# A change to a kernel

A Trainium2 kernel in raw Bass. Each change is traced through the code before it is run; then its result is given, and at the end why.

## The inputs

From the reference program:

~~~python
D_MODEL = 1024
BATCH = 1
SEQ = 256
DEPTH = 1
CTX_LEN = 256
GRID_W = 64
D_FOURIER = D_MODEL // 2
FOURIER_GROUPS = 4
FOURIER_GROUP_DIM = D_FOURIER // FOURIER_GROUPS
D_REC = D_MODEL - D_FOURIER
REC_HEADS = 4
REC_HEAD_DIM = D_REC // REC_HEADS
CHUNK = 64
SUB_CHUNK = 16
N_EXPERTS = 16
EC_CAPACITY_FACTOR = 2
D_EXPERT = 2816
NORM_EPS = 1e-6
D_IN = D_FOURIER + 5 * D_REC
N_ADA = 6
HEAD_DIM = 64
N_ATTN_HEADS = (D_MODEL // 2) // HEAD_DIM
ATTN_WIDTH = N_ATTN_HEADS * HEAD_DIM
MOBA_BLOCK = 256
MOBA_TOPK = 3
Q_CHUNK = 128
SGU_WIDTH = D_MODEL // 2
N_SGU_GROUPS = 8
SGU_GROUP_DIM = SGU_WIDTH // N_SGU_GROUPS
SGU_CHUNK = 128
D_FF = 4 * D_MODEL
N_MOD = 6
IN_WIDTH = 3 * ATTN_WIDTH + 2 * SGU_WIDTH + 2 * D_MODEL
EPS = 1e-6
_first_inputs = second_inputs
_narrow_inputs = second_inputs
DEPTH_3 = 2
N_ATT_HEADS = 8
ATT_WIDTH = N_ATT_HEADS * HEAD_DIM
N_CONV_GROUPS = 8
CONV_WIDTH = 512
MIX_WIDTH = ATT_WIDTH + CONV_WIDTH
IN_COLS = 4 * ATT_WIDTH + 4 * CONV_WIDTH
def setup_inputs(seed=0):
    out = dict(first_inputs(seed))
    for name, value in second_inputs(seed + 1).items():
        if name != "x":
            out[name + "_2"] = value
    for name, value in third_inputs(seed + 2).items():
        if name != "x":
            out[name + "_3"] = value
    return out
def setup_inputs(seed=0):
    import zlib
    import numpy as np
    out = dict(_drawn_inputs(seed))
    spreads = {}
    factors = {'ctx': 2.885,
     'c_ctx': 3.389,
     'g_mix': 4.074,
     'lb_logits': 3.625,
     'g_rec': 7.449,
     'g_ffn': 3.747,
     'b_ada_3': 8.0,
     'pre_norm_g_3': 7.95,
     'rel_bias_3': 8.0,
     'post_norm_g_3': 8.0}
    for name, (base, spread) in spreads.items():
        noise = np.random.default_rng([zlib.crc32(name.encode()), seed]).standard_normal(out[name].shape)
        drawn = base * np.exp(spread * noise) if base else spread * noise
        out[name] = jnp.asarray(drawn.astype(out[name].dtype))
    for name, factor in factors.items():
        out[name] = (out[name] * factor).astype(out[name].dtype)
    return out
~~~

## The kernel

This version passes the check below. Parts that the changes do not touch are left out, as marked.

~~~python
from contextlib import ExitStack
import numpy as np
import concourse.bass as bass
from concourse import mybir
F32 = mybir.dt.float32
F32R = mybir.dt.float32r
I32 = mybir.dt.int32
ALU = mybir.AluOpType
ACT = mybir.ActivationFunctionType
AX_X = mybir.AxisListType.X
P = 128
T = 256
NT = T // P
D = 1024
KD = D // P
EPS = 1e-6
HEADS = 4
EXPERTS = 16
SLOTS = 2 * T // EXPERTS
F_EXP = 2816
CG = 4
FJ = F_EXP // CG
FC = F_EXP // P
# ... lines 24 to 27 left out
WCOL = 384
UNIT = KD * WCOL
RING = 4
HI = 4
ADA_PASS = 3072
ADA_J = ADA_PASS // CG
EXP_UNITS = 24
LEVELS = 8
# ... lines 36 to 46 left out
CCOL = {}
_at = 0
for _n, _k in CONSTS:
    CCOL[_n] = (_at, _k)
    _at += _k
NCONST = _at
def constants():
    out = np.zeros((P, NCONST), np.float32)
    def put(name, a):
        at, k = CCOL[name]
        out[:, at:at + k] = np.asarray(a).reshape(P, k)
    i = np.arange(P)
    t = np.arange(T)
    put("ident", np.eye(P))
    put("ones", np.ones((P, P)))
    ang = 2 * np.pi * (np.outer(i, i) % P) / P
    put("dft_feat", np.concatenate([np.cos(ang), np.sin(ang)], 1))
# ... lines 64 to 67 left out
    put("causal", np.where(t[None, :] <= t[:, None], 0.0, NEG).reshape(NT, P, T).transpose(1, 0, 2))
    put("tri", (i[:, None] <= i[None, :]).astype(np.float32))
    put("slots", np.broadcast_to(np.arange(1, SLOTS + 1), (P, SLOTS)))
    lv = np.zeros((P, LEVELS, P))
    for n in range(LEVELS - 1):
# ... lines 73 to 75 left out
    lv[:, LEVELS - 1] = np.eye(P)
    put("levels", lv)
    off = np.arange(-(T - 1), T)
    n = np.abs(off)
    large = 8 + (np.log(np.maximum(n, 1).astype(np.float32) / np.float32(8)) / np.float32(np.log(128.0))
                 * np.float32(8)).astype(np.int32)
    bucket = np.where(off > 0, 16, 0) + np.where(n < 8, n, np.minimum(large, 15))
    count = sum(((n <= w // 2) & (n % d == 0)).astype(int) for w, d in ((128, 1), (512, 4), (2048, 16)))
    offsets = np.zeros((33, 512), np.float32)
# ... lines 85 to 96 stand in the diff
TAIL = 1
PAIRS = ATT // 2
IN3_ORDER = (0, 1, 2, 3, 4, 5, 6, 8, 9, 7, 10)
OUT3_ORDER = (0, 1, 2, 4, 5, 6, 7, 3)
UCOL = T + 2
class Plan:
    def __init__(self):
        self.n = 0
        self.ready = {}
        self.fill = [0] * SLOTS_ALL
        self.last = [None] * SLOTS_ALL
        self.before = {}
        self.where = {}
        self.used = {}
        self.counts = {"unit_used": 0, "ada_used": 0}
        self.turn = 0
# ... lines 113 to 115 left out
    def unit(self, dmas=1, by="unit_used", at=None):
        u = self.n
        self.n += 1
        if at is None:
            at = CYCLE[self.turn % RING]
            self.turn += 1
        self.where[u], self.before[u], self.last[at] = at, self.last[at], u
        self.fill[at] += 16 * dmas
        self.ready[u] = self.fill[at]
        self.counts[by] += 1
        self.used[u] = by, self.counts[by]
        return u
# ... lines 128 to 139 left out
    def dense(self, cols, kinds, turned=(), after=lambda i: None, flips=(), spare=(), order=None, pieces_of=None):
# ... lines 141 to 149 left out
        for n, k, inside in [pieces[i] for i in order or range(len(pieces))]:
# ... lines 151 to 166 left out
            if len(units) == 1:
                for it, bank in zip(items[1:], spare):
# ... lines 169 to 185 left out
def build(nc, inp, scratch, out):
    plan = Plan()
    ada = [[plan.unit() for _ in range(KD)]]
    ada.append([])
    def ada_after(i):
        if i < KD:
            ada[1].append(plan.unit())
    in1 = plan.dense(3072, lambda n: ["lat", "ctx"] if 8 <= n < 20 else ["lat"], [(8, 12)], ada_after)
# ... lines 194 to 203 stand in the diff
    for c0 in range(0, D, WCOL):
        w = min(WCOL, D - c0)
        u = plan.unit(2)
        ns = range(c0 // P, (c0 + w) // P)
        proj2.append(dict(u=u, c0=c0, w=w, items=[
            plan.block(u, n == ns[-1] and s == 1, n=n, col=n * P - c0, src=s) for s in (0, 1) for n in ns]))
    out2 = plan.dense(D, lambda n: ["merged"])
    ff1 = plan.dense(FF, lambda n: ["lat"], spare=(6, 7))
    ff2 = []
    for c0 in range(0, D, WCOL):
        w = min(WCOL, D - c0)
        us = []
        for _ in range(FF // D):
            us.append(plan.unit())
            if len(ada[5]) < KD:
                ada[5].append(plan.unit())
        ns = range(c0 // P, (c0 + w) // P)
        at = []
        for u in us:
            at.append([])
            for n in ns:
                if u == us[-1]:
                    it = plan.block(u, n == ns[-1], n=n, col=n * P - c0)
                    at[-1].append((it, plan.split(u, n * P - c0, w, it["done"])))
                else:
                    at[-1].append((None, plan.split(u, n * P - c0, w, plan.step(u, n == ns[-1]))))
        ff2.append(dict(us=us, c0=c0, w=w, at=at, items=[it for it, _ in at[-1]]))
    in3, out3 = [], []
    for _ in range(LAYERS3):
        in3.append(plan.dense(FF, lambda n: ["lat"], flips=[(FLIP_AT, "v")], spare=(6, 7), order=IN3_ORDER))
        out3.append(plan.dense(D, lambda n: ["cat"]))
    starts = {"in1": in1[0]["items"][0]["s"], "out1": out1[0]["items"][0]["s"], "in2": in2[0]["items"][0]["s"],
              "out2": out2[0]["items"][0]["s"], "ff1": ff1[0]["items"][0]["s"], "end": len(plan.splits)}
    ctx = ExitStack()
    with ctx:
        sems = {}
        def S(name):
            if name not in sems:
                sems[name] = ctx.enter_context(nc.semaphore(name))
            return sems[name]
        w_ready = [S(f"w_ready{i}") for i in range(SLOTS_ALL)]
        def sb(name, shape, dt=F32):
# ... lines 246 to 249 left out
        with nc.sbuf_tensor("w_hi_raw", [P, HI * KD * P], F32) as w_raw_t:
            w_raw = w_raw_t[:]
# ... lines 252 to 254 left out
        const = sb("const", [P, NCONST])
# ... lines 256 to 260 left out
        rs = sb("rs", [P, HEADS * T])
# ... lines 262 to 265 left out
        tail = sb("tail", [P, 776 + 1024])
# ... lines 267 to 278 left out
        ps = ctx.enter_context(nc.psum_tensor("ps", [P, 8, 512], F32))
        def ar(at, *shape):
            n = 1
            for s in shape:
                n *= s
            a = arena[:, at:at + n]
            if len(shape) == 2:
                a = a.rearrange("p (a b) -> p a b", a=shape[0])
            if len(shape) == 3:
                a = a.rearrange("p (a b c) -> p a b c", a=shape[0], b=shape[1])
            return a
        def C(name):
            at, k = CCOL[name]
            return const[:, at:at + k]
        ident, ones = C("ident"), C("ones")
        def V(name, n=0, k=1):
            return vec[:, VCOL[name] + n:VCOL[name] + n + k]
        K1 = 1024
        SQ = ar(0, KD, T)
# ... lines 298 to 305 left out
        U = ar(18 * K1, HEADS, T)
        Q = ar(19 * K1, HEADS, T)
        VT = ar(20 * K1, NT, 512)
        VC = ar(21 * K1, NT, 512)
        SG = ar(22 * K1, HEADS, T)
# ... lines 311 to 314 left out
        DFT = ar(2 * K1, NT, HEADS, T)
        QG = ar(0, 8, T)
        AT = ar(6 * K1, NT, HEADS, T)
        KT = ar(8 * K1, NT, 8, P)
        S0 = ar(14 * K1, 8, P)
        ROOTS = ar(0, NT * HEADS, P)
# ... lines 321 to 341 stand in the diff
        RELB = ar(22 * K1 + 512, ATT, P // ATT)
        OFFS = ar(25 * K1 + 512, 512)
# ... lines 344 to 350 stand in the diff
        UA = ar(9 * K1, 4, T)
        VS = ar(10 * K1, NT, 512)
        GA = ar(11 * K1, KD, T)
        GB = ar(13 * K1, KD, T)
# ... lines 355 to 383 left out
        R = rs[:, 0:UCOL]
        R_FIRST = rs[:, 512:512 + T]
        SUM2 = rs[:, 768:768 + T]
# ... lines 387 to 389 left out
        def slot(u, *shape, of=None):
            n = 1
            for s in shape:
                n *= s
            a = SLOT[plan.where[u]][:, 0:n] if of is None else of[:, plan.where[u], 0:n]
            if len(shape) == 2:
                return a.rearrange("p (a b) -> p a b", a=shape[0])
# ... lines 397 to 408 stand in the diff
            def load(u, dst, src):
                if plan.before[u] is not None:
                    name, n = plan.used[plan.before[u]]
                    sp.wait_ge(S(name), n)
                sp.dma_start(dst, src).then_inc(w_ready[plan.where[u]], 16)
            def load_ada(p, which=range(KD)):
                w, h = [(inp["w_ada"][0], 0), (inp["w_ada"][0], 1), (inp["w_ada_2"][0], 0),
                        (inp["w_ada_2"][0], 1), (inp["w_ada_3"][0], 0), (inp["w_ada_3"][1], 0)][p]
                for kc in which:
                    u = ada[p][kc]
                    load(u, slot(u, ADA_PASS), w[kc * P:(kc + 1) * P, h * ADA_PASS:(h + 1) * ADA_PASS])
# ... lines 420 to 424 left out
            sp.dma_start(X[:], inp["xT"]).then_inc(S("x_in"), 16)
            sp.dma_start(vec[:], inp["vec"]).then_inc(S("vec_in"), 16)
            sp.dma_start(const[:, 0:2 * P], inp["const"][:, 0:2 * P]).then_inc(S("small_in"), 16)
            sp.dma_start(CTX, inp["ctxT"]).then_inc(S("x_in"), 16)
            sp.dma_start(REL[0:33, :], inp["rel"]).then_inc(S("rel_in"), 16)
            sp.dma_start(OFFS[0:33, :], inp["offsets"]).then_inc(S("rel_in"), 16)
            load_ada(0)
            def after_in1(i):
                if i < KD:
                    load_ada(1, [i])
                if i == 2:
                    sp.dma_start(const[:, 2 * P:], inp["const"][:, 2 * P:]).then_inc(S("const_in"), 16)
                    sp.dma_start(WF, inp["w_fourier"][0].rearrange("g c d -> c g d")).then_inc(S("late_in"), 16)
                    sp.dma_start(WR[:], inp["w_router"][0].rearrange("(k p) e -> p k e", p=P)).then_inc(S("late_in"), 16)
            load_dense(in1, inp["w_in"][0], after_in1)
            for p in (2, 3):
                load_ada(p)
            load_dense(out1, inp["w_out"][0])
# ... lines 443 to 445 left out
            def load_expert(i):
                e, k = divmod(i, EXP_UNITS)
                if k < 16:
                    load(exp0 + i, slot(exp0 + i, F_EXP), (gate if k < 8 else up)[e, :, k % 8, :])
                else:
                    c0 = 3 * (k - 16)
                    c1 = min(c0 + 3, FC)
                    load(exp0 + i, slot(exp0 + i, (c1 - c0) * D), down[e, :, c0 * D:c1 * D])
# ... lines 454 to 471 stand in the diff
            sp.wait_ge(S(used_by[0]), used_by[1])
            view = inp["w_in_2"][0].rearrange("(k p) n -> p k n", p=P)
            for it in first["items"]:
                c = it["col"]
                sp.dma_start(slot(first["u"], KD, first["w"])[:, :, c:c + P],
                             view[:, :, first["c0"] + c:first["c0"] + c + P]).then_inc(S(plan.splits[it["s"]]["landed"]), 16)
# ... lines 478 to 486 left out
            v = inp["w_ff2_2"][0].rearrange("(b k p) n -> b p k n", b=FF // D, p=P)
            for i, g in enumerate(ff2):
                for b, u in enumerate(g["us"]):
                    load(u, slot(u, KD, g["w"]), v[b, :, :, g["c0"]:g["c0"] + g["w"]])
                    load_ada(5, range(KD)[4 * i + b:4 * i + b + 1])
# ... lines 492 to 494 left out
            for c in range(0, KD, 2):
                sp.wait_ge(S("x_final"), c + 2)
                sp.dma_start(out[:, c:c + 2, :], X[:, c:c + 2, :]).then_inc(S("stored"), 16)
            sp.wait_ge(S("stored"), 16 * KD // 2)
        @block.tensor
        def _(pe):
            def unit_ready(u):
                pe.wait_ge(w_ready[plan.where[u]], plan.ready[u])
            def count(ins, name):
                ins.then_inc(S(name), 1)
            def ada_unit(p, kc):
                u = ada[p][kc]
                unit_ready(u)
                if kc == 0 and p > 0:
                    pe.wait_ge(S("rows_out"), p)
                for i in range(2):
                    for j in range(CG):
                        at = ADA_J * j + ADA_J // 2 * i
                        m = pe.matmul(ps[32 * j:32 * j + 32, 6 + i, 0:ADA_J // 2], conds[:, kc, :],
                                      slot(u, ADA_PASS)[:, at:at + ADA_J // 2], start=(kc == 0),
                                      stop=(kc == KD - 1), skip_group_check=True)
                count(m, "unit_used")
            def turn(p):
                pe.wait_ge(S("rows_out"), p + 1)
                if p > 0:
                    pe.wait_ge(S("mod_ready"), p)
# ... lines 521 to 610 left out
            def raised_dense(units, two):
                def each(k, i):
# ... lines 613 to 640 left out
            pe.wait_ge(S("mod_ready"), 1)
# ... lines 642 to 649 left out
            def fill(k):
                for _ in range(k):
                    if todo:
                        p, kc = todo.pop(0)
# ... lines 654 to 684 left out
            for n in range(LEVELS):
                if n >= 1:
                    pe.wait_ge(S("qk_ready"), n)
                    pe.wait_ge(S("level_out"), n)
                base = 2 * ((n + 1) % 2)
                if n < LEVELS - 1:
                    mm = 1 << n
                    for t in range(NT):
                        for h in range(HEADS):
# ... lines 694 to 699 left out
                else:
                    for h in range(HEADS):
# ... lines 702 to 705 left out
                count(m, "level")
                if 2 <= n < 6:
# ... lines 708 to 711 left out
                    for g in range(4):
                        m = pe.transpose(ps[:, 5, P * g:P * g + P],
                                         KGC[:, 4 * (i % 2) + g, P * (i // 2):P * (i // 2) + P], ident)
                    count(m, "kt")
                if n >= 6:
# ... lines 717 to 724 left out
                    count(m, "s0")
                fill(2 if n < LEVELS - 1 else 0)
            pe.wait_ge(S("level_out"), LEVELS + 1)
            pe.wait_ge(S("s0_out"), 2)
            for h in range(HEADS):
                for t in range(NT):
# ... lines 731 to 750 stand in the diff
                for t in range(NT):
                    m = pe.matmul(ps[:, 4 + t, 0:16], H[:, k, P * t:P * t + P], WR[:, k, :],
                                  start=(k == 0), stop=(k == KD - 1))
            count(m, "logits")
            for t in range(NT):
                for k in range(KD):
                    m = pe.transpose(ps[:, 2 * t + k // 4, P * (k % 4):P * (k % 4) + P], H[:, k, P * t:P * t + P], ident)
            count(m, "h_turned")
            pe.wait_ge(S("aff"), 1)
# ... lines 760 to 766 stand in the diff
                m = pe.transpose(ps[:, 5, 16 * t:16 * t + 16], POS[0:16, P * t:P * t + P], ident[0:16, 0:16])
            count(m, "pos_turned")
            ada_unit(4, 6)
            pe.wait_ge(S("sel"), 1)
            pe.wait_ge(S("h_tok"), 4)
            for c in range(KD):
                for t in range(NT):
                    m = pe.matmul(ps[:, 3, SLOTS * c:SLOTS * c + SLOTS], HTOK[:, t, P * c:P * c + P], SEL[:, t, 0, :],
# ... lines 775 to 810 stand in the diff
                    s = plan.where[exp0 + k]
                    pe.wait_ge(w_ready[s], e * (16 * EXP_UNITS // SLOTS_ALL) + plan.ready[exp0 + k])
                    for i in range(2):
                        for j in range(CG):
                            at = FJ * j + FJ // 2 * i
                            m = pe.matmul(ps[32 * j:32 * j + 32, 2 * (k // 8) + i, 0:FJ // 2], XCUR[:, k % 8, :],
                                          SLOT[s][:, at:at + FJ // 2], start=(k % 8 == 0), stop=(k % 8 == 7),
                                          skip_group_check=True)
                    count(m, "unit_used")
                    each(k)
                pe.wait_ge(S("hid_t"), e + 1)
                pe.wait_ge(S("acc_done"), e + 1)
                for k in range(16, EXP_UNITS):
                    s = plan.where[exp0 + k]
                    pe.wait_ge(w_ready[s], e * (16 * EXP_UNITS // SLOTS_ALL) + plan.ready[exp0 + k])
                    c0 = 3 * (k - 16)
                    for c in range(c0, min(c0 + 3, FC)):
                        for j in range(CG):
                            at = D * (c - c0) + T * j
# ... lines 830 to 835 stand in the diff
                    for j in range(CG):
                        m = pe.matmul(ps[:, 4 + j, T * i:T * i + T], YE[32 * j:32 * j + 32, P * i:P * i + P],
                                      PGCUR[32 * j:32 * j + 32, :], start=True, stop=True)
# ... lines 839 to 846 stand in the diff
                for _ in range(QKV):
                    next(rest)
                def scores(c):
                    n = heads_done[0] + 2 * c
# ... lines 851 to 858 left out
                    count(m, "scores")
                def turn_probs(h):
# ... lines 861 to 864 left out
                    for kt in range(NT):
                        for t in range(NT):
                            m = pe.transpose(ps[:, 6, T * kt + P * t:T * kt + P * t + P],
                                             SC[:, n % 2, T * t + P * kt:T * t + P * kt + P], ident)
                    count(m, "pt")
                def values(c):
# ... lines 871 to 876 left out
                    for kt in range(NT):
                        for i in range(2):
                            m = pe.matmul(ps[64 * i:64 * i + 64, 7, 0:T], VA[:, kt, P * c + 64 * i:P * c + 64 * i + 64],
                                          PT[:, i, T * kt:T * kt + T], start=(kt == 0), stop=(kt == 1),
                                          skip_group_check=True)
                    count(m, "ao")
# ... lines 883 to 946 left out
        def _(act):
            made = {}
            def link(ins, name):
                made[name] = made.get(name, 0) + 1
                ins.then_inc(S(name), 1)
                act.wait_ge(S(name), made[name])
            def mark(ins, name):
                made[name] = made.get(name, 0) + 1
                ins.then_inc(S(name), 1)
# ... lines 956 to 962 left out
            def high_parts(end, group_end="end"):
                while split_next[0] < min(end, starts[group_end]):
# ... lines 965 to 968 left out
                    else:
                        act.wait_ge(w_ready[plan.where[c["u"]]], plan.ready[c["u"]])
                    if s >= HI:
                        act.wait_ge(S(plan.splits[s - HI]["done"][0]), plan.splits[s - HI]["done"][1])
# ... lines 973 to 985 left out
            def evacuate_scaled(it, dst, func=ACT.Identity, scale=1.0):
# ... lines 987 to 989 left out
                at = T if scale == 1.0 else T + 1
# ... lines 991 to 1042 left out
            def bias_row(h):
                r = P // ATT
                act.dma_start(scratch[h:h + 1, 0:P * 512].rearrange("a (r c j) -> (a r) c j", r=r, j=512)[:, :, 0:511],
                              BROW[r * h:r * h + r, 0:511].unsqueeze(1).broadcast_to([r, ATT, 511])).then_inc(S("bias_stored"), 16)
# ... lines 1047 to 1069 left out
            act.wait_ge(S("dft_feat"), 1)
            mark(act.activation(ar(2 * K1, 4, 512), ps[:, 0:4, :], ACT.Copy), "dft_out")
            act.wait_ge(S("dft_tok"), 1)
            mark(act.activation(Z, ps[:, 0:4, 0:T], ACT.Copy), "z_out")
            act.wait_ge(S("fourier"), 1)
            mark(act.activation(CAT[:, 0:HEADS, :], ps[:, 0:4, 0:T], ACT.Copy), "fourier_out")
            for i in range(4):
                act.wait_ge(S("kt"), i + 1)
                k = 4 * (i % 2)
                mark(act.activation(KT[:, i // 2, k:k + 4, :], ps[:, 5, :].rearrange("p (g d) -> p g d", g=4),
                                    ACT.Copy), "kt_out")
                if i == 0:
                    rows_out(2)
            for i in range(2):
                act.wait_ge(S("s0"), i + 1)
                mark(act.activation(S0[:, 4 * i:4 * i + 4, :], ps[:, 5, :].rearrange("p (g d) -> p g d", g=4),
                                    ACT.Copy), "s0_out")
# ... lines 1087 to 1089 left out
            high_parts(starts["out1"] + 3)
            act.preload_act_table(ACT.Sqrt)
            act.wait_ge(S("o_mean"), 1)
            mark(act.activation(rs[:, 0:NT * HEADS], rs[:, 0:NT * HEADS], ACT.Sqrt), "o_rooted")
            for g in out1:
                for it in g["items"]:
                    high_parts(it["s"] + HI, group[0])
                    act.wait_ge(S("evacuated"), it["b"] + 1)
                    mark(act.activation(SQ[:, it["n"], :], X[:, it["n"], :], ACT.Square), "x_squared")
# ... lines 1099 to 1101 left out
            for t in range(NT):
                mark(act.activation(AFF[:, t, :], AFF[:, t, :], ACT.Exp, bias=small[:, 40 + t:41 + t],
                                    accum_out=small[:, 42 + t:43 + t]), "aff_exp")
            act.wait_ge(S("h_turned"), 1)
            for t in range(NT):
                for i in range(2):
                    mark(act.activation(HTOK[:, t, 512 * i:512 * i + 512], ps[:, 2 * t + i, :], ACT.Copy), "h_tok")
# ... lines 1109 to 1132 stand in the diff
            result(EXPERTS - 1)
            high_parts(starts["in2"] + 3)
            for c in range(KD):
                raise_x(S_IN2, c, "x_new", c + 1)
            act.preload_act_table(ACT.Sqrt)
# ... lines 1138 to 1141 left out
            def flip_out(it):
                act.wait_ge(S(it["done"][0]), it["done"][1])
                mark(act.activation({"v": VA, "vs": VS}[it["flip"]][:, it["t"], :], ps[:, it["bank"], :], ACT.Copy),
# ... lines 1145 to 1175 left out
            def softmax_exp(rest, units, between=lambda h: None):
# ... lines 1177 to 1195 left out
                for c in range(PAIRS):
                    more = c + 1 < PAIRS
# ... lines 1198 to 1234 left out
            for t in range(NT):
                at = T - 1 - P * t
# ... lines 1237 to 1285 left out
        def _(dve):
            made = {}
            def link(ins, name="dve_step"):
                made[name] = made.get(name, 0) + 1
                ins.then_inc(S(name), 1)
                dve.wait_ge(S(name), made[name])
            def waits(name, n):
                dve.wait_ge(S(name), n)
# ... lines 1294 to 1297 left out
            def low_parts(end, group_end=None):
                while split_next[0] < min(end, starts[group_end or group[0]]):
                    s = split_next[0]
                    c = plan.splits[s]
                    at = slice(c["col"], c["col"] + P)
# ... lines 1303 to 1366 left out
            def mark(ins, name):
                made[name] = made.get(name, 0) + 1
                ins.then_inc(S(name), 1)
# ... lines 1370 to 1485 left out
            def level_out(n, level):
                waits("level", n + 1)
                base = 2 * (n % 2)
                if level < LEVELS:
                    mask = C("levels")[:, P * level:P * level + P].bitcast(I32)
                    for t in range(NT):
                        link(dve.copy_predicated(AT[:, t, :, P * t:P * t + P],
                                                 mask.unsqueeze(1).broadcast_to([P, HEADS, P]),
                                                 ps[:, base + t, :].rearrange("p (h x) -> p h x", h=HEADS)),
                             "dve_step" if t == 0 else "level_out")
                else:
                    for d in range(2):
                        link(dve.tensor_copy(AT[:, d, :, P * (1 - d):P * (1 - d) + P],
                                             ps[:, base + d, :].rearrange("p (h x) -> p h x", h=HEADS)),
# ... lines 1500 to 1502 left out
            for n in range(LEVELS):
                level_out(n, LEVELS - 1 if n == 0 else n - 1)
                waits("level", n + 2)
# ... lines 1506 to 1510 left out
                for a, side in ((KG, 0), (QG, 1)) if n < LEVELS - 1 else ((QG, 1),):
                    for d in range(2):
# ... lines 1513 to 1515 left out
                        link(tt(v, v, tot.unsqueeze(2).broadcast_to([P, 2 * nb, m]), ALU.mult),
                             "qk_ready" if a is QG and d == 1 else "dve_step")
                if n < LEVELS - 1:
# ... lines 1519 to 1521 left out
                if n in (5, 7):
                    mod_in(n // 2)
            level_out(LEVELS, LEVELS)
            waits("fourier_out", 1)
# ... lines 1526 to 1535 stand in the diff
            waits("o_rooted", 1)
            link(dve.reciprocal(root, root))
            full = [P, NT * HEADS, P]
            link(tt(ROOTS, ident.unsqueeze(1).broadcast_to(full), root.unsqueeze(2).broadcast_to(full), ALU.mult),
# ... lines 1540 to 1546 stand in the diff
            residual(out1, mod[:, 0, 16:24])
            rms(X, V("g_ffn", 0, 8), mod[:, 1, 8:16])
            waits("logits", 1)
            waits("modulated", 3 * KD)
            link(dve.tensor_copy(AFF, ps[:, 4:6, 0:16]), "logits_read")
            link(dve.tensor_reduce(small[:, 38:40], AFF, AX_X, ALU.max))
# ... lines 1553 to 1556 left out
            for t in range(NT):
                link(ts(AFF[:, t, :], AFF[:, t, :], small[:, 38 + t:39 + t], None, ALU.mult),
                     "dve_step" if t == 0 else "aff")
            waits("aff_turned", 1)
            work, mask, pos, one = WORK[0:16, :], MASK[0:16, :], POS[0:16, :], ONE[0:16, :]
            link(dve.tensor_copy(work, ps[0:16, 5, 0:T]))
            for _ in range(SLOTS // 8):
# ... lines 1564 to 1567 left out
            link(tt(pos, pos, mask, ALU.mult), "pos")
            waits("pos_turned", 1)
            link(dve.tensor_copy(POST, ps[:, 5, 0:32].rearrange("p (t e) -> p t e", t=NT)))
            for t in range(NT):
                link(tt(SEL[:, t, :, :], POST[:, t, :].unsqueeze(2).broadcast_to([P, EXPERTS, SLOTS]),
# ... lines 1573 to 1582 stand in the diff
                waits("unit_used", e * EXP_UNITS + (pe0 + 16))
                tt(HID.rearrange("p (i f) -> p i f", i=2), SIL, ps[:, 2:4, 0:FJ // 2], ALU.mult).then_inc(S("hid_done"), 1)
                waits("hid_done", e + 2)
                dve.transpose(HIDT, HID.rearrange("p (q c) -> p c q", c=FC)).then_inc(S("hid_t"), 1)
                waits("scattered", e + 2)
                tt(moe, moe, ps[:, 4:8, :], ALU.add).then_inc(S("acc_done"), 1)
                waits("acc_done", e + 2)
            group[0] = "out2"
            for c in range(KD):
                link(stt(X[:, c, :], MOE[:, c, :], mod[:, 1, 16 + c:17 + c], X[:, c, :], ALU.mult, ALU.add))
            link(dve.memset(rs[:, T:UCOL], 1.0))
# ... lines 1594 to 1597 left out
            waits("sil", EXPERTS)
            waits("unit_used", pe0 + EXPERTS * EXP_UNITS - EXP_UNITS + 16)
            link(tt(HID.rearrange("p (i f) -> p i f", i=2), SIL, ps[:, 2:4, 0:FJ // 2], ALU.mult), "hid_last")
            dve.transpose(HIDT, HID.rearrange("p (q c) -> p c q", c=FC)).then_inc(S("hid_t"), 1)
            waits("unit_used", pe0 + EXPERTS * EXP_UNITS - 5)
            raised_shift(mod[:, 2, 0:8])
            low_parts(starts["in2"] + 2)
            waits("scattered", EXPERTS + 1)
# ... lines 1606 to 1615 left out
            for c in range(1, KD):
                if c > 1:
                    waits("sum1", made["sum1"])
                mark(tt(SQ[:, 0, :], SQ[:, 0, :], SQ[:, c, :], ALU.add), "sum1")
# ... lines 1620 to 1634 left out
            def softmax(units, bias, ao_out, between=lambda h: None, gain=None):
# ... lines 1636 to 1672 left out
                for c in range(PAIRS):
                    more = c + 1 < PAIRS
# ... lines 1675 to 1750 left out
            for l in range(LAYERS3):
# ... lines 1752 to 1806 left out
                for i in range(KD + 3):
                    if i < KD:
                        mark(tt(MIX3[:, i, :], MIX3[:, i, :], rs[:, 0:T], ALU.mult), "mixed")
# ... lines 1810 to 1818 left out
        def _(pool):
            made = {}
            def link(ins, name="pool_step"):
                made[name] = made.get(name, 0) + 1
                ins.then_inc(S(name), 1)
                pool.wait_ge(S(name), made[name])
# ... lines 1825 to 1832 left out
            for n in range(LEVELS):
# ... lines 1834 to 1836 left out
                for d in range(2):
                    v = KGC[:, 4 * d:4 * d + 4, :].rearrange("p g (b two m) -> p (g b) two m", two=2, m=m)[:, :, d, :]
                    tot = pair[:, 2 * nb * d:2 * nb * d + 2 * nb, 1 - d]
                    link(pool.tensor_tensor(v, v, tot.unsqueeze(2).broadcast_to([P, 2 * nb, m]), ALU.mult),
                         "kgc_ready" if n == LEVELS - 1 and d == 1 else "pool_step")
                if n < LEVELS - 1:
                    o = nxt[n % 2][:, 0:4 * nb]
# ... lines 1844 to 1861 stand in the diff
    import concourse.bacc as _bacc
    from concourse.bass_utils import run_bass_kernel_spmd as _run
    a = {k: np.asarray(v) for k, v in inputs.items()}
    def feature_major(x):
        return np.ascontiguousarray(x.reshape(T, KD, P).transpose(2, 1, 0))
    names = {n: n for n, _ in VECTORS}
    vec = np.concatenate([a[n].reshape(-1, P).T for n in names], 1)
    const, offsets = constants()
    arrays = {
        "xT": feature_major(a["x"]), "ctxT": feature_major(a["ctx"]),
        "vec": np.ascontiguousarray(vec), "const": const, "offsets": offsets,
        "rel": np.concatenate([a["rel_bias_3"], np.ones((1, ATT), np.float32)], 0),
        "w_sgu": np.ascontiguousarray(a["w_sgu_2"][0].transpose(2, 0, 1)),
        "g_sgu": np.ascontiguousarray(np.broadcast_to(a["g_sgu_2"], (P, 512))),
# ... lines 1876 to 1883 left out
    inp = {n: nc.dram_tensor("in_" + n, v.shape, mybir.dt.from_np(v.dtype), kind="ExternalInput").ap()
# ... lines 1885 to 1889 left out
    return np.ascontiguousarray(r.results[0]["out_xT"].transpose(2, 1, 0).reshape(1, T, D))
~~~

## The check

Each version is built for the chip and then run in the instruction-level simulator with its race detector on. The run must end, and the outputs must be finite and agree with the reference within bounds. A version can fail by a data race, a semaphore race, a deadlock, NaN or inf, wrong values, a read of memory that it has not written, or a refusal by the build. The simulator fills memory that was never written with NaN and refuses most reads of bytes that still belong to an earlier tile.

## Change 1, to the kernel above

~~~diff
--- before.py
+++ after.py
@@ -85,12 +85,9 @@
     offsets[bucket, np.arange(off.size)] = 1.0
     offsets[32, :off.size] = np.where(count > 0, np.log(np.maximum(count, 1)), NEG)
     return out, offsets
-SLOTS_ALL = 8
+SLOTS_ALL = 12
 CYCLE = (2, 3, 1, 0)
-EXP_CYCLE = (6, 7, 4) + CYCLE + (5,)
 BROW_AT = 4
-GATHER_BANK = (5, 7)
-GATES_BANK = (6, 4)
 QKV = 10
 FLIP_AT = 13
 FIRST_HEAD = 6
@@ -194,10 +191,13 @@
     assert len(ada[1]) == KD
     ada += [[plan.unit() for _ in range(KD)] for _ in range(2)]
     out1 = plan.dense(D, lambda n: ["cat"])
-    ada += [[plan.unit() for _ in range(KD)], []]
+    o0, o1, o2 = [plan.where[g["u"]] for g in out1]
+    spare, = set(CYCLE) - {o0, o1, o2}
+    ada += [[plan.unit(at=s) for s in (spare, spare, o0, o1, o2, spare, o0, o1)], []]
+    exp_cycle = (11, 7, 9, 8, 10, 6, 4, 5, o2, spare, o0, o1)
     exp0, pe0 = plan.n, plan.counts["unit_used"]
     for i in range(EXPERTS * EXP_UNITS):
-        plan.unit(at=EXP_CYCLE[i % SLOTS_ALL])
+        plan.unit(at=exp_cycle[i % SLOTS_ALL])
     assert EXP_UNITS % SLOTS_ALL == 0
     in2 = plan.dense(4608, lambda n: ["lat"], flips=[(FLIP_AT, "v"), (21, "vs")], spare=(6, 7), pieces_of="in2_first")
     proj2 = []
@@ -321,21 +321,25 @@
         CAT = ar(4 * K1, KD, T)
         Z = ar(18 * K1, HEADS, T)
         WF = ar(24 * K1 + 512, HEADS, P)
-        HTOK = ar(2 * K1, NT, D)
-        XS = ar(8 * K1, KD, EXPERTS * SLOTS)
-        PG = ar(16 * K1, NT, EXPERTS, CG * SLOTS)
-        SEL = ar(1 * K1, NT, EXPERTS, SLOTS)
-        PGT = ar(12 * K1, EXPERTS, T)
-        SIL = ar(16 * K1, 2, FJ // 2)
-        HID = ar(17 * K1, FJ)
-        HIDT = ar(18 * K1, FC, SLOTS)
-        YE = ar(19 * K1, 256)
-        XCUR = ar(0, KD, SLOTS)
-        PGCUR = ar(19 * K1 + 512, T)
+        def over(name, at, *shape):
+            n = shape[0] if len(shape) == 1 else shape[0] * shape[1]
+            a = const[:, CCOL[name][0] + at:CCOL[name][0] + at + n]
+            return a if len(shape) == 1 else a.rearrange("p (a b) -> p a b", a=shape[0])
+        HTOK = ar(0, NT, D)
         MOE = ar(2 * K1, KD, T)
-        WORK = ar(256, T)
-        MASK = ar(512, T)
-        POS = ar(768, T)
+        SEL = ar(7 * K1, NT, EXPERTS, SLOTS)
+        XCUR = over("dft_feat", 0, KD, SLOTS)
+        PGCUR = over("dft_feat", 256, T)
+        HIDT = over("dft_feat", 512, FC, SLOTS)
+        WORK = over("levels", 0, T)
+        MASK = over("levels", 256, T)
+        POS = over("levels", 512, T)
+        PGRAW = over("levels", 768, NT, CG * SLOTS)
+        SIL = tail[:, 0:FJ].rearrange("p (a b) -> p a b", a=2)
+        HID = tail[:, FJ:2 * FJ]
+        YE = tail[:, 2 * FJ:2 * FJ + 256]
+        SELCUR = rs[:, 832:832 + NT * SLOTS].rearrange("p (t s) -> p t s", t=NT)
+        AFFCUR = rs[:, 896:896 + NT]
         AFF = rs[:, 512:544].rearrange("p (t e) -> p t e", t=NT)
         POST = rs[:, 544:576].rearrange("p (t e) -> p t e", t=NT)
         ONE = rs[:, 576:832]
@@ -344,7 +348,7 @@
         REL = ar(22 * K1, ATT)
         BROW = ar(25 * K1, 512)
         SLOT = [ring[:, i, :] for i in range(RING)] + \
-            [w_raw[:, 0:UNIT], ar(4 * K1, UNIT), ar(20 * K1, UNIT), ar(23 * K1, UNIT)]
+            [w_raw[:, 0:UNIT]] + [ar(i * K1, UNIT) for i in (4, 20, 23, 8, 11, 14, 17)]
         QA2 = ar(2 * K1, 4, T)
         KA2 = ar(3 * K1, 4, T)
         VA = ar(23 * K1 + 8, NT, 512)
@@ -397,12 +401,6 @@
             if len(shape) == 3:
                 return a.rearrange("p (a b c) -> p a b c", a=shape[0], b=shape[1])
             return a
-        def gate_selection(eng, t):
-            full = [P, EXPERTS, CG, SLOTS]
-            eng.tensor_tensor(PG[:, t, :, :].rearrange("p e (j s) -> p e j s", j=CG),
-                              SEL[:, t, :, :].unsqueeze(2).broadcast_to(full),
-                              AFF[:, t, :].unsqueeze(2).unsqueeze(3).broadcast_to(full),
-                              ALU.mult).then_inc(S(f"gated{t}"), 1)
         block = ctx.enter_context(nc.Block())
         @block.sync
         def _(sp):
@@ -454,18 +452,28 @@
             def used(u):
                 name, n = plan.used[u]
                 sp.wait_ge(S(name), n)
+            sp.wait_ge(S("kt"), 4)
+            load_expert(0)
             load_ada(4, range(1))
+            sp.wait_ge(S("level"), LEVELS + 1)
+            load_expert(2)
+            sp.wait_ge(S("qk_ready"), LEVELS)
             sp.wait_ge(S("bias_stored"), 16 * ATT)
+            load_expert(1)
+            sp.wait_ge(S("s0"), 2)
+            load_expert(3)
+            sp.wait_ge(S("o_done"), HEADS)
+            load_expert(4)
+            load_ada(4, range(1, 2))
             sp.wait_ge(S("x_split"), 3 * KD)
-            load_expert(0)
-            load_expert(1)
-            load_ada(4, range(1, 3))
+            load_expert(5)
+            load_ada(4, range(2, 4))
             used(out1[-1]["u"])
-            load_expert(2)
-            load_ada(4, range(3, KD))
+            load_expert(6)
+            load_ada(4, range(4, KD))
             sp.wait_ge(S("h_turned"), 1)
             load_expert(7)
-            for i in [3, 4, 5, 6] + list(range(8, EXPERTS * EXP_UNITS)):
+            for i in range(8, EXPERTS * EXP_UNITS):
                 load_expert(i)
             first = in2[0]
             used_by = plan.used[plan.before[first["u"]]]
@@ -731,20 +739,21 @@
                     pe.matmul(ps[:, h, 0:T], VT[:, t, P * h:P * h + P], AT[:, t, h, :], start=(t == 0), stop=False)
                 for d in range(2):
                     m = pe.matmul(ps[:, h, 0:T], S0[:, 4 * d + h, :], QG[:, 4 * d + h, :], start=False, stop=(d == 1))
-            count(m, "o_done")
-            pe.wait_ge(S("o_squared"), 1)
-            for t in range(NT):
-                for h in range(HEADS):
+                count(m, "o_done")
+            for h in range(HEADS):
+                pe.wait_ge(S("o_squared"), h + 1)
+                for t in range(NT):
                     m = pe.matmul(ps[:, 5, HEADS * t + h:HEADS * t + h + 1], SQ[:, h, P * t:P * t + P], ones[:, 0:1],
                                   start=True, stop=True)
             count(m, "o_summed")
+            ada_unit(4, 0)
             pe.wait_ge(S("o_diagonal"), 1)
             for t in range(NT):
-                m = pe.matmul(ps[:, 6 + t, :], ones, ROOTS[:, HEADS * t:HEADS * t + HEADS, :], start=True, stop=True)
+                m = pe.matmul(ps[:, 4 + t, :], ones, ROOTS[:, HEADS * t:HEADS * t + HEADS, :], start=True, stop=True)
             count(m, "o_spread")
             dense(out1)
             column_sums(False)
-            for kc in range(3):
+            for kc in range(1, 4):
                 ada_unit(4, kc)
             for k in range(KD):
                 pe.wait_ge(S("modulated"), 2 * KD + k + 1)
@@ -760,7 +769,7 @@
             for t in range(NT):
                 m = pe.transpose(ps[0:16, 5, P * t:P * t + P], AFF[:, t, :], ident)
             count(m, "aff_turned")
-            for kc in range(3, 6):
+            for kc in range(4, 6):
                 ada_unit(4, kc)
             pe.wait_ge(S("pos"), 1)
             for t in range(NT):
@@ -775,36 +784,26 @@
                                   start=(t == 0), stop=(t == NT - 1))
             count(m, "x_first")
             ada_unit(4, 7)
-            def gather(c):
-                if c >= 2:
-                    pe.wait_ge(S("xs_out"), c - 1)
+            def turn_gates(e):
+                pe.wait_ge(S("pg_raw"), e + 1)
                 for t in range(NT):
-                    m = pe.matmul(ps[:, GATHER_BANK[c % 2], :], HTOK[:, t, P * c:P * c + P], SEL[:, t, :, :],
-                                  start=(t == 0), stop=(t == NT - 1))
-                count(m, "xs")
-            def turn_gates(g):
-                if g == 0:
+                    m = pe.transpose(ps[:, 6, P * t:P * t + P], PGRAW[:, t, :], ident)
+                count(m, "gates")
+            def gather(e, c):
+                if c == 0:
+                    pe.wait_ge(S("sel_cur"), e + 1)
+                for i in (c, c + 1):
                     for t in range(NT):
-                        pe.wait_ge(S(f"gated{t}"), 1)
-                if g == 1:
-                    pe.wait_ge(S("mod_ready"), 5)
-                if g >= 2:
-                    pe.wait_ge(S("pgt_out"), g - 1)
-                for i in range(2):
-                    for t in range(NT):
-                        m = pe.transpose(ps[:, GATES_BANK[g % 2], T * i + P * t:T * i + P * t + P],
-                                         PG[:, t, 2 * g + i, :], ident)
-                count(m, "pgt")
+                        m = pe.matmul(ps[:, 5, SLOTS * i:SLOTS * i + SLOTS], HTOK[:, t, P * i:P * i + P], SELCUR[:, t, :],
+                                      start=(t == 0), stop=(t == NT - 1))
+                if c == KD - 2:
+                    count(m, "gathered")
             def beside_first(k):
-                if k < 16 and k % 2 == 0:
-                    gather(k // 2)
                 if k == 0:
                     turn(4)
-                if k in (1, 3, 5, 7, 9, 11, 13):
-                    turn_gates(k // 2)
-                if k == 14:
-                    turn_gates(7)
-            def expert(e, each=lambda k: None):
+                if k == 8:
+                    pe.wait_ge(S("mod_ready"), 5)
+            def expert(e, each=lambda k: None, more=True):
                 pe.wait_ge(S("xcur"), e + 1)
                 pe.wait_ge(S("hid_done"), e + 1)
                 for k in range(16):
@@ -830,6 +829,12 @@
                             m = pe.matmul(ps[32 * j:32 * j + 32, 4, 0:T], HIDT[:, c, :], SLOT[s][:, at:at + T],
                                           start=(c == 0), stop=(c == FC - 1), skip_group_check=True)
                     count(m, "unit_used")
+                    if k == 16:
+                        turn_gates(e)
+                    if more and 17 <= k < 17 + KD // 2:
+                        gather(e, 2 * (k - 17))
+                if more:
+                    pe.wait_ge(S("xcur"), e + 2)
                 pe.wait_ge(S("ye"), e + 1)
                 pe.wait_ge(S("pgcur"), e + 1)
                 for i in range(2):
@@ -839,8 +844,9 @@
                 count(m, "scattered")
             pe.sem_inc(S("scattered"), 1)
             expert(0, beside_first)
-            with pe.Fori(1, EXPERTS) as e:
+            with pe.Fori(1, EXPERTS - 1) as e:
                 expert(e)
+            expert(EXPERTS - 1, more=False)
             rest = raised_dense(in2, True)
             heads_done = [0]
             def attention(rest, units, QA, KA):
@@ -1109,24 +1115,29 @@
             act.wait_ge(S("x_first"), 1)
             mark(act.activation(XCUR, ps[:, 3, 0:KD * SLOTS].rearrange("p (k s) -> p k s", k=KD), ACT.Copy), "xcur")
             rows_out(4)
-            for i in range(KD):
-                act.wait_ge(S("xs"), i + 1)
-                mark(act.activation(XS[:, i, :], ps[:, GATHER_BANK[i % 2], :], ACT.Copy), "xs_out")
-                act.wait_ge(S("pgt"), i + 1)
-                mark(act.activation(PGT[:, 2 * i:2 * i + 2, :],
-                                    ps[:, GATES_BANK[i % 2], :].rearrange("p (e t) -> p e t", e=2), ACT.Copy), "pgt_out")
             def gate(e):
                 act.wait_ge(S("unit_used"), e * EXP_UNITS + (pe0 + 8))
                 act.wait_ge(S("hid_done"), e + 1)
                 act.activation(SIL, ps[:, 0:2, 0:FJ // 2], ACT.Silu).then_inc(S("sil"), 1)
+            def gates_out(e):
+                act.wait_ge(S("gates"), e + 1)
+                act.wait_ge(S("scattered"), e + 1)
+                act.activation(PGCUR, ps[:, 6, 0:T], ACT.Copy).then_inc(S("pgcur"), 1)
+            def gathered_out(e):
+                act.wait_ge(S("gathered"), e + 1)
+                act.activation(XCUR, ps[:, 5, 0:KD * SLOTS].rearrange("p (k s) -> p k s", k=KD),
+                               ACT.Copy).then_inc(S("xcur"), 1)
             def result(e):
                 act.wait_ge(S("unit_used"), e * EXP_UNITS + (pe0 + EXP_UNITS))
                 act.wait_ge(S("scattered"), e + 1)
                 act.activation(YE, ps[:, 4, 0:T], ACT.Copy).then_inc(S("ye"), 1)
             with act.Fori(0, EXPERTS - 1) as e:
                 gate(e)
+                gates_out(e)
+                gathered_out(e)
                 result(e)
             gate(EXPERTS - 1)
+            gates_out(EXPERTS - 1)
             group[0] = "out2"
             act.wait_ge(S("unit_used"), pe0 + EXPERTS * EXP_UNITS - 5)
             high_parts(starts["in2"] + 1)
@@ -1526,10 +1537,11 @@
             split(CAT, 0, HEADS)
             group[0] = "in2"
             low_parts(starts["out1"] + 3)
-            waits("o_done", 1)
             O = ar(K1, HEADS, T)
-            link(dve.tensor_copy(O, ps[:, 0:4, 0:T]))
-            link(tt(SQ[:, 0:4, :], O, O, ALU.mult), "o_squared")
+            for h in range(HEADS):
+                waits("o_done", h + 1)
+                link(dve.tensor_copy(O[:, h, :], ps[:, h, 0:T]))
+                link(tt(SQ[:, h, :], O[:, h, :], O[:, h, :], ALU.mult), "o_squared")
             waits("o_summed", 1)
             root = rs[:, 0:NT * HEADS]
             link(ts(root, ps[:, 5, 0:NT * HEADS], 1.0 / P, EPS, ALU.mult, ALU.add), "o_mean")
@@ -1540,7 +1552,7 @@
                  "o_diagonal")
             waits("o_spread", 1)
             o = O.rearrange("p h (t x) -> p t h x", t=NT)
-            link(tt(o, o, ps[:, 6:8, :].rearrange("p t (h x) -> p t h x", h=HEADS), ALU.mult))
+            link(tt(o, o, ps[:, 4:6, :].rearrange("p t (h x) -> p t h x", h=HEADS), ALU.mult))
             for h in range(HEADS):
                 link(stt(CAT[:, HEADS + h, :], O[:, h, :], V("g_rec", h), SG[:, h, :], ALU.mult, ALU.mult))
                 split(CAT, HEADS + h)
@@ -1573,10 +1585,8 @@
                         C("slots").unsqueeze(1).broadcast_to([P, EXPERTS, SLOTS]), ALU.is_equal),
                      "dve_step" if t == 0 else "sel")
             dve.sem_inc(S("hid_done"), 1)
-            gate_selection(dve, 0)
+            link(dve.memset(MOE, 0.0), "acc_done")
             mod_in(4)
-            waits("xs", KD)
-            link(dve.memset(MOE, 0.0), "acc_done")
             moe = MOE.rearrange("p (j i) t -> p j (i t)", j=CG)
             with dve.Fori(0, EXPERTS - 1) as e:
                 waits("sil", e + 1)
@@ -1844,18 +1854,27 @@
                     link(pool.tensor_tensor(o, pair[:, :, 0], pair[:, :, 1], ALU.mult))
                     cur = o
             pool.wait_ge(S("sel"), 1)
-            gate_selection(pool, 1)
-            pool.wait_ge(S("xs_out"), KD)
-            xs = XS.rearrange("p k (e s) -> p k e s", e=EXPERTS)
-            pool.wait_ge(S("pgt_out"), EXPERTS // 2)
-            xs = xs[:, :, 1:, :]
-            with pool.Fori(0, EXPERTS - 1) as e:
-                pool.wait_ge(S("scattered"), e + 1)
-                pool.tensor_copy(PGCUR, PGT[:, e, :]).then_inc(S("pgcur"), 1)
-                pool.wait_ge(S("unit_used"), e * EXP_UNITS + (pe0 + 16))
-                pool.tensor_copy(XCUR, xs[:, :, e, :]).then_inc(S("xcur"), 1)
-            pool.wait_ge(S("scattered"), EXPERTS)
-            pool.tensor_copy(PGCUR, PGT[:, EXPERTS - 1, :]).then_inc(S("pgcur"), 1)
+            later = SEL[:, :, 1:, :]
+            full = [P, NT, CG, SLOTS]
+            def gates_of(e):
+                pool.tensor_copy(AFFCUR, AFF[:, :, e]).then_inc(S("aff_cur"), 1)
+                pool.wait_ge(S("aff_cur"), e + 1)
+                pool.tensor_tensor(PGRAW.rearrange("p t (j s) -> p t j s", j=CG),
+                                   SELCUR.unsqueeze(2).broadcast_to(full),
+                                   AFFCUR.unsqueeze(2).unsqueeze(3).broadcast_to(full),
+                                   ALU.mult).then_inc(S("pg_raw"), 1)
+                pool.wait_ge(S("pg_raw"), e + 1)
+            link(pool.tensor_copy(SELCUR, SEL[:, :, 0, :]))
+            gates_of(0)
+            pool.tensor_copy(SELCUR, later[:, :, 0, :]).then_inc(S("sel_cur"), 1)
+            with pool.Fori(1, EXPERTS - 1) as e:
+                pool.wait_ge(S("gates"), e)
+                pool.wait_ge(S("gathered"), e)
+                gates_of(e)
+                pool.tensor_copy(SELCUR, later[:, :, e, :]).then_inc(S("sel_cur"), 1)
+            pool.wait_ge(S("gates"), EXPERTS - 1)
+            pool.wait_ge(S("sel_cur"), EXPERTS - 1)
+            gates_of(EXPERTS - 1)
             pool.wait_ge(S("evacuated"), out_by(in3[0], 0))
             link(pool.memset(ZP, 0.0), "zp_zero")
 def kernel(**inputs):
~~~

### Trace

1. Hunks in order.
 - Plan constants: `SLOTS_ALL` goes 8 to 12, and the expert cycle and two bank tuples go.
 - Plan: `ada[4]` gets fixed slots (spare, spare, o0, o1, o2, spare, o0, o1), still created after `out1`. Experts cycle over 12 slots.
 - Layout: HTOK and SEL move in the arena. XCUR, PGCUR, HIDT, WORK, MASK, POS, PGRAW lie over constants, SIL, HID, YE over `tail`, SELCUR and AFFCUR in `rs`. SLOT gains four arena slots.
 - `gate_selection` goes.
 - SP: expert units 0 to 4 load early behind kt, level, qk_ready, s0, o_done.
 - PE: `o_done` and `o_squared` per head, `ada_unit(4, 0)` before `dense(out1)`, `o_spread` in banks 4 and 5, and per-expert `turn_gates` (bank 6) and `gather` (bank 5).
 - ACT: `gates_out` and `gathered_out`.
 - DVE: per-head squares, earlier MOE memset.
 - Pool: SELCUR, AFFCUR, PGRAW loop.

2. Slot ranges. In K words: slot 5 is 4-7, 8 is 8-11, 9 is 11-14, 10 is 14-17, 11 is 17-20, 6 is 20-23, 7 is 23-26. HTOK is 0-2, MOE 2-4, SEL 7-8. They are disjoint, inside the range slot 7 already reached. `tail` needs 704+704+256 = 1664 of 1800. PGRAW ends at 768+256 = 1024, exactly the 8*128 of "levels". HIDT ends at 512+704 = 1216 after the start of "dft_feat". The order and sizes of CONSTS are left out.

3. Do early expert loads overwrite live data? Unit 3 (slot 8) holds KT, last read for s0, and waits `s0` 2. Unit 4 (slot 10) holds S0 and waits `o_done` 4. Unit 0 (slot 11) holds Z, U and Q. It waits `kt` 4, and ACT's order puts `fourier_out` before its kt loop. The buffers at lines 298 to 305 and 311 to 314 are left out, so the rest of those ranges stays unchecked.

4. Per-head squares. QG is at 0-2K, with heads h and 4+h at 256h and 1024+256h. DVE after `o_done` h+1 writes O[h] at 1024+256h and SQ[h] at 256h, the two blocks head h has finished reading. Bank h is finished too, while PE writes bank h+1. `o_squared` reaches 4 and PE waits h+1. This holds.

5. Pool loop. First SELCUR = expert 0, and PGRAW is made with pg_raw 1. Then SELCUR = expert 1, sel_cur 1. Trip e=1 waits gates 1 and gathered 1, makes gates 1 (pg_raw 2), and SELCUR becomes `later[1]`, expert 2, sel_cur 2. Trip 14 gives sel_cur 15 and expert 15. The end waits gates 15 and sel_cur 15, then makes pg_raw 16. Reads of AFFCUR, and SELCUR overwrites, stand behind waits on `aff_cur` and `pg_raw`. Gathered e implies PE waited sel_cur e, so SELCUR has landed.

6. Expert banks. For e >= 1, expert e passes `acc_done` e+1 before k=16, so bank 6 has been read by DVE. Gates go to bank 6, read by ACT before `pgcur` e+1, and PE waits that before scattering into 4-7. Gather fills bank 5 at k=17 to 20. ACT reads it for `xcur` e+2, which PE waits. XCUR's readers (k<16) precede `gathered` on PE, whose matmuls complete in order by the Trainium skill's TensorE page. For e=15, `more=False`, no gather, and ACT calls no `gathered_out`. Counts are 15 gathered and 16 gates. There is no cycle.

7. Tail of the experts. `EXPERTS * EXP_UNITS - 5` means unit 18 of the last expert is done. Index 18 mod 12 = 6 is slot 4, so `w_raw` is free for `high_parts`. This still matches.

8. `o_spread` in banks 4 and 5. DVE's `mod_in(3)` at n=7 precedes its O work, and bank 5's sums were read before `o_diagonal`. Dense banks are left out. Scores, pt and ao claim the upper ones, so 0-3 looks likely for dense.

9. `ada_unit(4, 0)` before `dense(out1)`. Is the numbering still right? `unit` does `self.counts[by] += 1` and `self.used[u] = by, self.counts[by]` at creation. Let N be the count before out1. The three out1 units (384, 384, 256 columns) get N+1, N+2, N+3, and `ada[4][0]` gets N+4. PE counts `ada_unit` with `count(m, "unit_used")` unconditionally. It now does so first, so ada makes N+1 and out1 makes N+2, N+3, N+4.

10. Do dense units count on the same semaphore? `pe0 = plan.counts["unit_used"]` includes them unless `dense` passes another `by`. The ff2 units take the default and are interleaved with `ada[5]`. The dense body is left out, but used values follow creation order, and `plan.block(u, n == ns[-1], ...)` takes a last-of-unit flag and returns a `done` pair whose name varies (`S(it["done"][0])`). That fits the last block of a unit signalling with `unit_used`.

11. Who is hurt? SP first. `load_ada(4, range(1, 2))` waits `ada[4][0]`, N+4, now reached only after all of out1. SP is in order, so later loads into o0, o1, o2 are held behind it: late but safe. No deadlock, as out1's weights were loaded earlier.

12. The readers of out1's results next. Blocks per unit are 3, 3, 2. For block n=2, `residual(out1, ...)` would wait `unit_used` N+1, already reached by `ada_unit(4, 0)`. DVE goes on after block 1 and may read block 2's bank while PE is still to write it or writing it. Block 5's wait of N+2 is met by unit 0's end, and block 7's N+3 by unit 1's end. Every last block is released one unit early. The PSUM page makes a PE write beside a DVE read of one bank a collision. The high-part buffer waits on `splits[s - HI]["done"]` slip likewise.

13. Is it a semaphore race? All increments of `unit_used` come from PE in order, so the count is not ambiguous. What is unordered is the data.

14. Weighing. The Pool, ACT and expert-loop handshakes balance. The fault met first is step 12, at out1: unordered PSUM accesses on any schedule, given that dense signals last blocks by `unit_used`. That rests on lines left out but is implied by `pe0` and the `last` flag. The forecast is a data race. If the done pairs use another semaphore, the version would likely pass, the early expert loads being its riskiest accesses.

Verdict before the run: it fails with a data race (chance of passing: 36 in 100).

### Result

The version failed with a data race.

~~~text
PsumBankConflict: PSUM bank conflict (core 0): DVE READ(ps) and the earlier PE WRITE(ps) both use PSUM bank 2, partitions 0-31, and nothing orders them: the earlier instruction is PE instruction #1463 and engine DVE is only synchronized with PE instructions through #1460.
Prior Instruction I-2759 :  PE Matmult out=[dt.float32@ps_set+1024:[[4096, 128], [1, 256]]] in=[dt.float32r@x_parts_set+3840:[[4096, 128], [1, 256]], dt.float32r@w_hi_set+2944:[[4096, 128], [1, 128]]] start_tensor_calc=False stop_tensor_calc=True tile_size=(128, 128) tile_position=(0, 0)  update:S[unit_used]++1
Current Instruction I-11406 : DVE TensorScalarPtr wait:S[unit_used]>=42 out=[dt.float32@X_set+512:[[2048, 128], [1, 256]]] in=[dt.float32@ps_set+1024:[[4096, 128], [1, 256]], dt.float32@mod_set+18:[[144, 128], [1, 1]], dt.float32@X_set+512:[[2048, 128], [1, 256]]] op0=AluOpType.mult reverse0=False op1=AluOpType.add reverse1=False apply_transpose=False is_tensor_scalar_addr=False is_scalar_tensor_tensor=True is_tensor_tensor_scan=False negate_second_output=False  update:S[evacuated]++1
~~~

## Trying a fix

Step 12 found it, from step 9's numbering. The DVE reads `X` at +512 and `mod` at +18, block 2 of `out1`; its wait `unit_used>=42` is met by `ada_unit(4, 0)`. Nothing orders it after the write of bank 2 by PE instruction #1463, whose own increment it was meant to wait for.

~~~diff
--- before.py
+++ after.py
@@ -191,8 +191,10 @@
     assert len(ada[1]) == KD
     ada += [[plan.unit() for _ in range(KD)] for _ in range(2)]
+    spare = CYCLE[(plan.turn + RING - 1) % RING]
+    ada.append([plan.unit(at=spare)])
     out1 = plan.dense(D, lambda n: ["cat"])
     o0, o1, o2 = [plan.where[g["u"]] for g in out1]
-    spare, = set(CYCLE) - {o0, o1, o2}
-    ada += [[plan.unit(at=s) for s in (spare, spare, o0, o1, o2, spare, o0, o1)], []]
+    ada[4] += [plan.unit(at=s) for s in (spare, o0, o1, o2, spare, o0, o1)]
+    ada.append([])
     exp_cycle = (11, 7, 9, 8, 10, 6, 4, 5, o2, spare, o0, o1)
     exp0, pe0 = plan.n, plan.counts["unit_used"]
~~~

Creation order now equals PE order: `ada[4][0]` takes N+1 and `out1` N+2 to N+4, so residual reads, split buffers and SP loads wait for the right units. `out1` takes three turns, leaving the fourth slot as `spare`; the fill order per slot and the total stay. What remains is what the race hid: left-out banks of `column_sums` beside the open group in 6 and 7, early expert loads and the constants' layout. Chance of passing: 75 in 100.

The patched version failed with a data race.

~~~text
RaceCondition: Single-core race (core 0)
WRITE(u_lo) without proper synchronization with prior op WRITE(arena) that updates w_ready5 to 512, but this WRITE only waited on w_ready5 >= 496. The prior op is SDMA packets on HWDGE queue of SP (qSPDynamicHW) engines 0,1,2,3,4,5,6,7,8,9,10,11,12,13,14,15 (#440 on engine 0).
Prior Instruction I-921 :  SP DMACopy wait:S[unit_used]>=420 out=[dt.float32@arena_set+4096:[[26688, 128], [1, 3072]]] in=[dt.float32@in_w_exp_down_set+43262976:[[22528, 128], [1, 3072]]] queue=qSPDynamicHW mode=Copy oob_is_err=True cce_op=AluOpType.bypass single_packet=False ant_dge_precooked=True  update:S[w_ready5]+=16
[cut]
~~~

### A second try, on top of the first

The first fault is gone; a hidden one shows. The printed source offset is 15 * 2883584 + 9 * 1024: expert 15's unit 19, load 32 of slot 5, raising `w_ready5` to 512. Its 3072 words fill 4K to 7K. `u_lo` is likely written over part of 5K to 7K once the DVE has waited `pe0 + EXPERTS * EXP_UNITS - 5`, the end of unit 18, when the PE has waited only 496, for unit 7. The message is cut. `EXP_CYCLE` kept slot 5 last: unit 23 carries one chunk, 1024 words, leaving 5K to 7K alone. `exp_cycle` put slot 5 at 7, hence 19. Repair: put it last again. A later wait would move the tail's overlap. Slots 8 to 11, 6, 7 and 4 end by unit 18.

~~~diff
--- before.py
+++ after.py
@@ -197,5 +197,5 @@
     ada[4] += [plan.unit(at=s) for s in (spare, o0, o1, o2, spare, o0, o1)]
     ada.append([])
-    exp_cycle = (11, 7, 9, 8, 10, 6, 4, 5, o2, spare, o0, o1)
+    exp_cycle = (11, 7, 9, 8, 10, 6, 4, o2, spare, o0, o1, 5)
     exp0, pe0 = plan.n, plan.counts["unit_used"]
     for i in range(EXPERTS * EXP_UNITS):
~~~

Unit 23 again touches only 4K to 5K, and unit 11, slot 5's last full load, is consumed before unit 18. Unit 7 moves to `o2` and waits `ada[4][4]`, unit 10 to `o1` and waits `ada[4][7]`; both were loaded earlier, so no cycle forms, and each slot still gets two loads per expert. The risks left are where `u_lo` lies and whether later buffers meet the new places in `tail`, `rs` and the constants. Chance of passing: 77 in 100.

The patched version passed the check.

The run confirms both repairs together, and the first try's run shows the planning hunk cured the first race; nothing was run on a chip. The patch cures, keeping the early `ada_unit(4, 0)`. It gives up some prefetch: unit 7 waits for `ada[4][4]`, and slot 5, free at `h_turned`, waits for unit 11. Where `u_lo` lies, and that the DVE writes it, were guesses at left-out lines. Holding that write for unit 19 could also serve.

## Why change 1 failed

`plan.unit` fixes each target when the unit is planned: `self.used[u] = by, self.counts[by]`. PE must therefore count the units that share a semaphore in the order in which the plan creates them. Before the change, all `ada[4]` units ran after `out1`, so plan and execution agreed.

The second fault has its own rule: work released at the end of unit 18 may touch only bytes that no later unit's load writes, unless it also waits for that later unit to be used. Before the change, `EXP_CYCLE` ended in 5, so slot 5's load still outstanding there was the short unit 23. The wait `- 5` was kept while the cycle under it changed.

A chip would be harmed by the first fault: the wait can pass before the sum is complete, and the PSUM page says a TensorE write beside a VectorE read of one bank and quadrant raises an error and returns wrong data. Not run.

The trace in hindsight. The forecast was right. Step 12 decided it, built on the numbering of step 9. Step 10 inferred from left-out lines that out1's last blocks signal `unit_used`; the printed `update:S[unit_used]++1` and the wait on 42 settle that. Step 12's remark on the high-part buffer rests on left-out lines too and stays likely. Step 7 checked slot 4 against the wait at unit 18 but not the slots of units 19 to 23, and the second race lay there, at slot 5. Step 14 was therefore wrong to say that the version would likely pass if the done pairs used another semaphore: the second race does not depend on them. It also named the early expert loads as the riskiest accesses, while the second race is at a load near the end of the last expert. The patched version passed with the expert loop's handshakes of steps 5 and 6 unchanged. Step 8's dense banks rested on left-out lines; the message puts block 2 in bank 2, as guessed. The buffers that step 3 left unchecked met no race in the patched version.

To carry over. When a change moves work on an engine whose semaphore targets come from a plan-time counter, compare the order in which the plan creates the units with the order in which the engine increments, and recount every wait on a unit that the moved work crosses. When it reorders a ring of slots, list which loads are still outstanding at every wait that names a fixed unit, and which bytes each writes.
